# A change to a kernel

A Trainium2 kernel in raw Bass. Each change is traced through the code before it is run; then its result is given, and at the end why.

## The inputs

From the reference program:

~~~python
D_MODEL = 1024
BATCH = 1
SEQ = 512
DEPTH = 2
N_MIXERS = 4
HEAD_DIM = 64
ROPE_THETA = 500000.0
ROT_DIM = HEAD_DIM // 4
Q_BLOCK = 128
A_HEADS = 16
A_KV_HEADS = 4
A_WINDOW = 128
B_HEADS = 16
B_Q_RANK = 384
B_KV_RANK = 256
B_NOPE = 64
B_ROPE = 32
B_V = 64
C_HEADS = 16
C_KV_HEADS = 4
C_CMP_LEN = 32
C_CMP_STRIDE = 16
C_CMP_HIDDEN = 128
C_SEL_LEN = 64
C_N_SEL = 16
C_WINDOW = 512
D_HEADS = 8
D_SUB = 64
M_GROUPS = 4
M_PER_GROUP = 8
M_EXPERTS = M_GROUPS * M_PER_GROUP
M_TOPK = 2
M_HIDDEN = 512
LN_EPS = 1e-5
RMS_EPS = 1e-6
D_MIX = D_MODEL
N_GROUPS = 4
GROUP_WIDTH = D_MIX // N_GROUPS
N_HEADS_GROUP = GROUP_WIDTH // HEAD_DIM
CONF_KERNEL = 31
SHORT_KERNEL = 3
FFN_KERNEL = 3
D_FF = 2816
BLOCK_Q = 128
RET_CHUNK = 128
ROPE_BASE = 10000.0
NORM_EPS = 1e-6
N_IN_SLICES = 12
D_IN = N_IN_SLICES * GROUP_WIDTH
_drawn_inputs = setup_inputs
def setup_inputs(seed=0):
    out = dict(first_inputs(seed))
    for name, value in second_inputs(seed + 1).items():
        if name != "x":
            out[name + "_2"] = value
    return out
def setup_inputs(seed=0):
    import zlib
    import numpy as np
    out = dict(_drawn_inputs(seed))
    spreads = {}
    factors = {'b_q_norm': 7.01, 'b_kv_norm': 3.987, 'conf_dw_b_2': 2.848, 'conf_ln_b_2': 5.999}
    for name, (base, spread) in spreads.items():
        noise = np.random.default_rng([zlib.crc32(name.encode()), seed]).standard_normal(out[name].shape)
        drawn = base * np.exp(spread * noise) if base else spread * noise
        out[name] = jnp.asarray(drawn.astype(out[name].dtype))
    for name, factor in factors.items():
        out[name] = (out[name] * factor).astype(out[name].dtype)
    return out
~~~

## The kernel

This version passes the check below. Parts that the changes do not touch are left out, as marked.

~~~python
import math
from contextlib import ExitStack
import numpy as np
import concourse.bass as bass
from concourse import mybir
F32, BF16, I32, U32 = mybir.dt.float32, mybir.dt.bfloat16, mybir.dt.int32, mybir.dt.uint32
F32R = mybir.dt.float32r
ALU = mybir.AluOpType
ACT = mybir.ActivationFunctionType
AX = mybir.AxisListType
P = 128
SEQ = 512
D = 1024
NT = SEQ // P
ND = D // P
HD = 64
NEG = -1.0e30
DEPTH = 2
ALPHA = (2 * DEPTH) ** 0.25
LN_EPS, RMS_EPS = 1e-5, 1e-6
A_HEADS, A_KV, WINDOW = 16, 4, 128
B_HEADS, B_QR, B_KVR, B_NOPE, B_ROPE, B_V = 16, 384, 256, 64, 32, 64
GROUPS, PER_GROUP, TOPK, HIDDEN = 4, 8, 2, 512
# ... lines 24 to 40 left out
C_ID, C_ONE, C_TRISB, C_TRIRANK, C_BLK, C_RA, C_RB, C_RR = range(0, 1024, 128)
# ... lines 42 to 48 left out
C_END = C_MASKS + P
# ... lines 50 to 60 left out
    for st in starts:
# ... lines 62 to 92 left out
class Stage:
    def __init__(self, nc, name):
        self.nc, self.name, self.ctx, self.sem_ctx, self.sems = nc, name, ExitStack(), ExitStack(), []
    def sem(self, name):
        self.sems.append(self.sem_ctx.enter_context(self.nc.semaphore(f"{self.name}_{name}")))
# ... lines 98 to 111 stand in the diff
class Link:
    def __init__(self, eng, sem):
        self.eng, self.sem, self.n = eng, sem, 0
    def __call__(self, ins):
        self.n += 1
        ins.then_inc(self.sem, 1)
        self.eng.wait_ge(self.sem, self.n)
# ... lines 119 to 123 left out
class Core:
    def __init__(self, nc, a, out):
        self.nc, self.a, self.out, self.stale = nc, a, out, []
        self.resid = nc.alloc_sbuf_tensor("resid", [P, NT, D], F32)
        self.cst = nc.alloc_sbuf_tensor("cst", [P, C_END], F32)
# ... lines 129 to 132 left out
        self.ps = nc.alloc_psum_tensor("ps", [P, 8, 512], F32)
    def attention_buffers(self, st):
        self.hT, self.ring = st.sb("hT", [P, ND, SEQ]), st.sb("ring", [P, 6, 2048])
    def clear_stale(self, eng):
# ... lines 137 to 142 stand in the diff
        self.stale = []
    def const(self, at, n=P):
        return self.cst[:, at:at + n]
    @property
    def ident(self):
# ... lines 148 to 153 left out
    def __init__(self, st, name, shape):
        self.hi, self.lo = st.sb(name + "_hi", shape, F32R), st.sb(name + "_lo", shape, F32R)
# ... lines 156 to 160 left out
    def __init__(self, k, name, at):
        self.nc, self.name, self.at = k.nc, name, at
    def put(self, name, kb, shape, dt=F32):
        end = int(kb * 1024) + math.prod(shape[1:]) * (2 if dt == BF16 else 4)
        assert int(kb * 1024) % 32 == 0 and self.at + end <= self.nc.sbuf_usable_end, (name, self.at + end)
        return self.nc.alloc_sbuf_tensor_at(f"{self.name}_{name}", shape, dt, offset=self.at + int(kb * 1024))
# ... lines 167 to 300 left out
class AfterMix:
    def __init__(self, st, plan, name, gain_kb, small_kb):
        self.gain, self.shift = plan.put(name + "gain", gain_kb, [P, D]), plan.put(name + "shift", gain_kb + 4, [P, D])
        self.stats, self.mv, self.lnv, self.rs, self.eps = plan.row(small_kb, [
            (name + n, shape, F32) for n, shape in (("stats", [P, NT, 2, 6]), ("mv", [P, NT, 2]), ("lnv", [P, NT]), ("rs", [P, NT]), ("eps", [P, 1]))])
        (self.gain_in, self.out_made, self.evacuated, self.counted, self.var_ready, self.logged, self.rooted, self.gained, self.normed) = (
            st.sem(name + n) for n in ("gain_in", "out_made", "evacuated", "counted", "var_ready", "logged", "rooted", "gained", "normed_x"))
    def load_gains(self, k, sp, layer, n):
        sp.dma_start(self.gain[:, :], k.a["ln_g"][layer, n:n + 1, :].to_broadcast([P, D])).then_inc(self.gain_in, 16)
        sp.dma_start(self.shift[:, :], k.a["ln_b"][layer, n:n + 1, :].to_broadcast([P, D])).then_inc(self.gain_in, 16)
    def add(self, k, dve, t, half, bank):
# ... lines 312 to 316 left out
        dve.bn_stats(self.stats[:, t, half, :], part).then_inc(self.counted, 1)
# ... lines 318 to 326 stand in the diff
        act.wait_ge(self.var_ready, t + 1)
        act.activation(self.lnv[:, t:t + 1], self.mv[:, t, 1:2], ACT.Ln, bias=self.eps[:, 0:1]).then_inc(self.logged, 1)
# ... lines 329 to 339 stand in the diff
    def turn(self, k, pe, rt, t):
        pe.wait_ge(self.normed, t + 1)
        if t:
            pe.wait_ge(rt.taken, 2 * t)
        for j in range(ND):
# ... lines 345 to 350 stand in the diff
WIN_UNITS = [(0, 0, 0), (1, 0, 0), (0, 0, 1), (1, 0, 1), (0, 1, 0), (1, 1, 0), (0, 1, 1), (1, 1, 1),
             (2, 0, 0), (2, 0, 1), (2, 1, 0), (2, 1, 1), (3, 0, 0), (3, 0, 1), (3, 1, 0), (3, 1, 1)]
WIN_DONE = [max(u for u, (n, _, _) in enumerate(WIN_UNITS) if n == t) + 1 for t in range(NT)]
def window_layer(k, base, layer, r, weights):
    st = Stage(k.nc, "win")
    plan = Plan(k, "win", base)
    x = plan.split("x", 0, 16, [P, ND, SEQ])
    ring = [plan.split(f"w{n}", 32 + 16 * n, 40 + 16 * n, [P, 2048]) for n in range(3)]
    second_out = plan.split("w_o2", 16, 24, [P, 2048])
    raw = plan.put("raw", 80, [P, 2, 2048])
# ... lines 361 to 368 left out
     expd, normed, turned, turned_kept, mixed, o_hi, o_lo, cleared, chain) = (st.sem(n) for n in (
        "ident_in", "cst_in", "tab_in", "sink_in", "cast", "x_turned", "x_hi", "x_lo", "hi_made", "lo_made", "proj", "v_kept", "bare_kept",
        "rotated", "placed", "scored", "maxed", "expd", "normed", "turned", "turned_kept", "mixed", "o_hi", "o_lo", "cleared", "chain"))
    x_in, loaded = [st.sem(f"x{t}") for t in range(NT)], [st.sem(f"loaded{n}") for n in range(2)]
    a = k.a
    K, V, Q, O = 0, 1, 2, 6
# ... lines 375 to 378 left out
    tile_banks = lambda t: k.ps[:, 2 * t:2 * t + 2, :].rearrange("p b c -> p (b c)")
    by_column = lambda t: tile_banks(t).rearrange("p (j c) -> p j c", j=ND)
    cols = lambda t: slice(t * P, (t + 1) * P)
# ... lines 382 to 444 left out
        def _(pool):
            pool.memset(am.eps[:, :], LN_EPS).then_inc(cleared, 1)
            pool.wait_ge(cleared, 1)
# ... lines 448 to 628 left out
            def split_high(t):
                act.wait_ge(x_turned, t + 1)
                act.activation(x[0][:, :, cols(t)], by_column(t), ACT.Copy).then_inc(x_hi, 1)
            def high(p):
                free = {3: 2, 4: 6, 5: 8, 6: 10, 7: 12, 8: 14, 9: 14}
                if p in free:
                    act.wait_ge(proj, free[p])
                act.wait_ge(loaded[p % 2], loads_of(p))
                act.activation(laid(p, pieces[p][0][:, :]), as_read(p), ACT.Copy).then_inc(hi_made, 1)
# ... lines 638 to 736 left out
            def split_low(t):
                dve.wait_ge(x_hi, t + 1)
                dve.tensor_tensor(x[1][:, :, cols(t)], by_column(t), x[0][:, :, cols(t)].bitcast(F32), ALU.subtract).then_inc(x_lo, 1)
            def low(p):
                dve.wait_ge(hi_made, p + 1)
                hi, lo = pieces[p]
                dve.tensor_tensor(laid(p, lo[:, :]), as_read(p), laid(p, hi[:, :].bitcast(F32)), ALU.subtract).then_inc(lo_made, 1)
# ... lines 744 to 848 left out
class Routes:
    def __init__(self, nc, name):
        self.weight = nc.alloc_sbuf_tensor(f"{name}_weight", [P, TOPK, NT], F32)
        self.take = nc.alloc_sbuf_tensor(f"{name}_take", [P, COLS], I32)
        self.put = nc.alloc_sbuf_tensor(f"{name}_put", [P, COLS], I32)
        self.expert = nc.alloc_sbuf_tensor(f"{name}_expert", [1, COLS], I32)
        self.blocks = nc.alloc_sbuf_tensor(f"{name}_blocks", [1, 1], I32)
        self.rows_in, self.ys_out = nc.alloc_semaphore(f"{name}_rows_in"), nc.alloc_semaphore(f"{name}_ys_out")
        self.x_dram = nc.dram_tensor(f"{name}_x", (SEQ, D), F32, kind="Internal").ap()
        self.y_dram = nc.dram_tensor(f"{name}_y", (SEQ * TOPK * 2, D // 2), F32, kind="Internal").ap()
class ExpertWeights:
    def __init__(self, k, st):
        self.k = k
        more = st.sb("weights", [P, WEIGHT_SETS - 1, 6, 2048])
        sets = [k.ring[:, :, :]] + [more[:, s] for s in range(WEIGHT_SETS - 1)]
        self.gate_up = [[w[:, 2 * m:2 * m + 2, :].rearrange("p s (j c) -> p (s j) c", c=HIDDEN) for m in range(2)] for w in sets]
        self.down = [w[:, 4:6, :].rearrange("p s (j c) -> p (s j) c", c=D) for w in sets]
        self.loaded = [[st.sem(f"loaded{s}_{c}") for c in range(6)] for s in range(WEIGHT_SETS)]
        self.used = [[st.sem(f"used{s}_{c}") for c in range(6)] for s in range(WEIGHT_SETS)]
    def load(self, sp, layer, s, e, before, chunks=range(6)):
# ... lines 869 to 883 left out
        for sems in self.loaded + self.used:
# ... lines 885 to 894 left out
def experts(k, layer, r, weights):
    st = Stage(k.nc, f"moe{layer}")
    xs, xsT = st.sb("xs", [SLOTS, D]), st.sb("xsT", [P, ND, SLOTS])
    silu, hid, hidT, ys = st.sb("silu", [P, 256]), st.sb("hid", [P, 256]), st.sb("hidT", [P, 2, P]), st.sb("ys", [P, 512])
    take, put = st.sb("take", [SLOTS, 1], I32), st.sb("put", [P, 1], I32)
    (take_set, put_set, rows_turned, xsT_kept, silued, hid_kept, hid_turned, hidT_kept, ys_kept, tick_sp, tick_pool, tick_pe, cleared, grown) = (
        st.sem(n) for n in ("take_set", "put_set", "rows_turned", "xsT_kept", "silued", "hid_kept", "hid_turned", "hidT_kept",
                            "ys_kept", "tick_sp", "tick_pool", "tick_pe", "cleared", "grown"))
    rows_in, ys_out = r.rows_in, r.ys_out
    row_of_tile = xs[:, :].rearrange("s (c p j) -> s c j p", c=2, j=4)
    hid_of_tile = hid[:, :].rearrange("s (p j) -> s j p", j=2)
    loaded, used = weights.loaded, weights.used
    count = dict(min_val=1, max_val=MAX_BLOCKS - EXPERTS + 1)
    with k.nc.Block() as block:
# ... lines 909 to 999 left out
        def _(dve):
# ... lines 1001 to 1016 left out
# ... lines 1017 to 1078 stand in the diff
    plan = Plan(k, "lat", base)
# ... lines 1080 to 1086 stand in the diff
    c_q, c_kv = plan.split("c_q", 32, 38, [P, 3, SEQ]), plan.split("c_kv", 74, 172, [P, 2, SEQ])
# ... lines 1088 to 1095 left out
    cm = AfterMix(st, plan, "c", 170, 180.75)
# ... lines 1097 to 1109 stand in the diff
    cuts = (0, 256, 512, B_QR + B_KVR + B_ROPE)
# ... lines 1111 to 1114 left out
    tile_banks = lambda t: k.ps[:, 2 * t:2 * t + 2, :].rearrange("p b c -> p (b c)")
    by_column = lambda t: tile_banks(t).rearrange("p (j c) -> p j c", j=ND)
    cols = lambda t: slice(t * P, (t + 1) * P)
    units = LAT_UNITS
    scale = (B_NOPE + B_ROPE) ** -0.5
# ... lines 1120 to 1132 left out
    whole = lambda p, low: (downs[p] if p < UQ else outs[p - O])[low][:, 0:size(p)]
# ... lines 1134 to 1144 left out
    with k.nc.Block() as block:
        @block.sync
        def _(sp):
            def load(p):
# ... lines 1149 to 1154 left out
                elif p < UKV:
                    src = a["b_w_uq"][0, (p - UQ) * P:(p - UQ + 1) * P, :]
                elif p < O:
                    src = a["b_w_ukv"][0, (p - UKV) * P:(p - UKV + 1) * P, :]
                else:
# ... lines 1160 to 1177 stand in the diff
                sp.dma_start(gains[:, 3:5], a["b_kv_norm"][0].rearrange("(j p) -> p j", p=P)).then_inc(small_in, 16)
            rt.load_router(k, sp, layer)
# ... lines 1180 to 1201 left out
        def _(pool):
            pool.memset(cm.eps[:, :], LN_EPS).then_inc(cleared, 1)
            pool.memset(rms_eps[:, :], RMS_EPS).then_inc(cleared, 1)
            pool.memset(am.eps[:, :], LN_EPS).then_inc(cleared, 1)
            k.clear_stale(pool)
# ... lines 1207 to 1212 stand in the diff
                pe.wait_ge(cm.normed, t + 1)
# ... lines 1214 to 1301 left out
            def out_part(t, e):
# ... lines 1303 to 1312 left out
                for j in range(2 * (e % 4), 2 * (e % 4) + 2):
                    if t == 0 and half == 0 and j % 2 == 0:
                        pe.wait_ge(lo_made, done_of(O + j // 2))
                    ins = split_matmul(pe, k.ps[:, out_bank(t, half), :], [y[:, j, cols(t % 2)] for y in o],
# ... lines 1317 to 1324 stand in the diff
            down_tile(1, slice(0, 2 * P))
            turn_x(3)
            pe.wait_ge(x_lo, NT)
# ... lines 1328 to 1381 left out
        def _(act):
            def split_high(t):
                act.wait_ge(x_turned, t + 1)
# ... lines 1385 to 1391 stand in the diff
                    act.wait_ge(kr_made, 4)
# ... lines 1393 to 1451 left out
            def out_high(u):
                n, g = units[u]
                act.wait_ge(mixed, u + 1)
                if n >= 2:
# ... lines 1456 to 1471 stand in the diff
            high(4)
# ... lines 1473 to 1522 left out
# ... lines 1523 to 1535 stand in the diff
            def low(p):
                dve.wait_ge(hi_made, done_of(p))
                src = raw[:, p % 2, 0:size(p)]
                if split(p):
                    for lo, hi, one in zip(stores(p, 1), stores(p, 0), parts(p, src)):
                        dve.tensor_tensor(lo, one, hi.bitcast(F32), ALU.subtract).then_inc(lo_made, 1)
                else:
                    dve.tensor_tensor(whole(p, 1), src, whole(p, 0).bitcast(F32), ALU.subtract).then_inc(lo_made, 1)
# ... lines 1544 to 1571 left out
            def norms(u):
# ... lines 1573 to 1577 left out
                ins.then_inc(normed, 1)
            def out_low(u):
                n, g = units[u]
# ... lines 1581 to 1600 stand in the diff
            dve.wait_ge(small_in, 32)
# ... lines 1602 to 1657 left out
# ... lines 1658 to 1665 stand in the diff
        (self.proj, self.kept, self.zeroed, self.tables_in, self.decay_in, self.scored, self.z_kept, self.z_exp, self.ln_done, self.sp_done,
# ... lines 1667 to 1672 left out
# ... lines 1673 to 1681 stand in the diff
    plan = Plan(k, "l", k.nc.sbuf_base)
# ... lines 1683 to 1704 left out
    out_gains = [plan.put(f"out_gain{n}", 36 + 4 * n, [P, D]) for n in range(2)]
    end_gains = [plan.put(f"end_gain{n}", 24 + 4 * n, [P, D]) for n in range(2)]
# ... lines 1707 to 1712 stand in the diff
    ring += [tuple(y[:, :] for y in x) for x in outs] + in_w
    ring += [ring[AT_OUT], tuple(y[:, :] for y in second_up)] + [in_w[n % 2] for n in range(2, 2 * STEPS)]
    ring += [(in_w + in_h)[d % 4] for d in range(STEPS - 1)] + [tuple(y[:, :] for y in last_down)]
    views = lambda n, j: [x.rearrange("p (j c) -> p j c", j=j) for x in ring[n]]
    loaded, hi_made, lo_made = [st.sem(f"loaded{n}") for n in range(2)], st.sem("hi_made"), st.sem("lo_made")
    rows_in, par_turned, par_kept, first_gain, end_gain_in, chain, stored, cleared = (
        st.sem(n) for n in ("rows_in", "par_turned", "par_kept", "first_gain", "end_gain_in", "chain", "stored", "cleared"))
    sig = [Signals(st, l) for l in range(DEPTH)]
    opening = Rounds(st, "open", False, True)
# ... lines 1722 to 1724 left out
    index_of = lambda g: order_of_rounds.index(g)
    before_layer = lambda l: ending[l - 1] if l else opening
    n_par = (88, 74, 62)
    a = k.a
    tile_banks = lambda t: k.ps[:, 2 * t:2 * t + 2, :].rearrange("p b c -> p (b c)")
# ... lines 1730 to 1743 left out
    with k.nc.Block() as block:
        @block.sync
        def _(sp):
            def load(l, n):
                m = PIECES * l + n
                src, j = source(l, n)
                if m >= 2:
                    sp.wait_ge(lo_made, m - 1)
                sp.dma_start(raw[:, m % 2, :].rearrange("p (j c) -> p j c", j=j), src).then_inc(loaded[m % 2], 16)
# ... lines 1753 to 1767 left out
            for l in range(DEPTH):
                x = sig[l]
                for n in range(2 if l == 0 else 0, PIECES):
# ... lines 1771 to 1776 stand in the diff
# ... lines 1777 to 1783 left out
            for t in range(NT):
                sp.wait_ge(ending[-1].added, t + 1)
                sp.dma_start(k.out[0, t * P:(t + 1) * P, :], k.resid[:, t, :]).then_inc(stored, 16)
            sp.wait_ge(stored, 16 * NT)
# ... lines 1788 to 1794 stand in the diff
# ... lines 1795 to 1799 left out
        def _(pe):
            def turn(g, t):
                pe.wait_ge(g.scaled, t + 1)
                for j in range(ND):
                    ins = pe.transpose(k.ps[:, 2 * t + j // 4, (j % 4) * P:(j % 4 + 1) * P], xn_of(g)[t % 2][:, j * P:(j + 1) * P], k.ident)
                ins.then_inc(g.turned, 1)
# ... lines 1806 to 1818 left out
            def up_unit(l, i, q, cols):
                whi, wlo = views(AT_UP + 2 * i + q // 2, ND)
                m = q % 2
                for j in range(ND):
# ... lines 1823 to 1836 stand in the diff
            def mixer(l):
                x = sig[l]
                def project(u):
                    s, i = UNITS[u]
                    if i == 0:
                        ready(l, s)
                    if u >= 8:
                        pe.wait_ge(x.kept, u - 7 if u < 10 else u - 1)
                    unit(l, u).then_inc(x.proj, 1)
# ... lines 1846 to 1915 left out
                def ret_mix(p):
                    pe.wait_ge(x.ret_done, 8 * p + 8)
                    pe.wait_ge(x.kept, DONE[RV])
# ... lines 1919 to 1925 stand in the diff
                project(10)
# ... lines 1927 to 2010 left out
            def feed_forward(l):
# ... lines 2012 to 2047 left out
                for t in range(NT):
# ... lines 2049 to 2065 stand in the diff
        @block.scalar
        def _(act):
            def high(l, n):
# ... lines 2069 to 2095 left out
                elif l:
                    act.wait_ge(sig[l - 1].down_used, 4 + 2 * n)
                m = PIECES * l + n
# ... lines 2099 to 2107 stand in the diff
                    act.wait_ge(g.turned, t - 1)
                if g.mix:
                    act.wait_ge(made, t + 1)
# ... lines 2111 to 2118 stand in the diff
                act.wait_ge(g.turned, t + 1)
                act.activation(tile_cols(h.hi, t), by_column(t), ACT.Copy).then_inc(g.h_hi, 1)
            def finish_all(g, made):
# ... lines 2122 to 2129 left out
            def mixer(l):
# ... lines 2131 to 2159 left out
                def inverse_root(dst, src, stat, scale, rsd):
                    act.wait_ge(x.stat, stat)
                    act.activation(dst, src, ACT.Ln, scale=scale, bias=eps[:, 0:1]).then_inc(x.logs, 1)
                    act.wait_ge(x.logs, rsd)
# ... lines 2164 to 2169 stand in the diff
                    keep(2 + i, glu[:, i, CONF_K - 1:])
# ... lines 2171 to 2249 left out
            def feed_forward(l):
                x = sig[l]
                for i in range(STEPS):
# ... lines 2253 to 2265 left out
                    for m in range(2):
                        act.wait_ge(x.product, 2 * i + m + 1)
# ... lines 2268 to 2290 stand in the diff
                high(l, AT_UP)
# ... lines 2292 to 2302 left out
        def _(dve):
            link = Link(dve, chain)
            def low(l, n):
                m = PIECES * l + n
                hi, lo = ring[n]
                dve.wait_ge(hi_made, m + 1)
# ... lines 2309 to 2316 stand in the diff
                r, xn = index_of(g), xn_of(g)[t % 2]
                if g.mix:
# ... lines 2319 to 2325 left out
            def split_low(g, t):
                dve.wait_ge(g.h_hi, t + 1)
                dve.tensor_tensor(tile_cols(h.lo, t), by_column(t), tile_cols(h.hi, t).bitcast(F32), ALU.subtract).then_inc(g.h_lo, 1)
# ... lines 2329 to 2337 left out
            def mixer(l):
# ... lines 2339 to 2373 left out
                def low_of_y(n, dst, src, hi):
                    dve.wait_ge(x.y_high, n + 1)
                    dve.tensor_tensor(dst, src, hi.bitcast(F32), ALU.subtract).then_inc(x.y_low, 1)
# ... lines 2377 to 2382 stand in the diff
                low(l, 4)
# ... lines 2384 to 2414 left out
                decayed(0, 2)
                low(l, 10)
# ... lines 2417 to 2424 stand in the diff
                dve.sem_inc(x.conv_done, 1)
# ... lines 2426 to 2458 left out
            def feed_forward(l):
                x = sig[l]
                for i in range(STEPS):
# ... lines 2462 to 2474 left out
                    for m in range(2):
                        dve.wait_ge(x.act_hi, 2 * i + m + 1)
# ... lines 2477 to 2487 stand in the diff
                low(l, AT_UP + 1)
                dve.wait_ge(sig[l].gains_in, 32)
# ... lines 2490 to 2502 left out
def program(nc, a, out):
    k = Core(nc, a, out)
    routes = [Routes(nc, f"r{layer}") for layer in range(DEPTH)]
# ... lines 2506 to 2509 left out
    window_layer(k, base, 0, routes[0], weights)
    experts(k, 0, routes[0], weights)
# ... lines 2512 to 2519 stand in the diff
# ... lines 2520 to 2533 left out
~~~

## The check

Each version is built for the chip and then run in the instruction-level simulator with its race detector on. The run must end, and the outputs must be finite and agree with the reference within bounds. A version can fail by a data race, a semaphore race, a deadlock, NaN or inf, wrong values, a read of memory that it has not written, or a refusal by the build. The simulator fills memory that was never written with NaN and refuses most reads of bytes that still belong to an earlier tile.

## Change 1, to the kernel above

~~~diff
--- before.py
+++ after.py
@@ -98,14 +98,6 @@
         return self.sems[-1]
     def sb(self, name, shape, dt=F32):
         return self.ctx.enter_context(self.nc.sbuf_tensor(f"{self.name}_{name}", shape, dt))
-    def close(self):
-        with self.nc.Block() as block:
-            @block.gpsimd
-            def _(pool):
-                for s in self.sems:
-                    pool.sem_clear(s)
-        self.ctx.close()
-        self.sem_ctx.close()
     def retire(self, k):
         self.ctx.close()
         k.stale.append(self)
@@ -137,6 +129,26 @@
         for st in self.stale:
             for s in st.sems:
                 eng.sem_clear(s)
+    def sweep(self, loads):
+        sems = [s for st in self.stale for s in st.sems]
+        third = -(-len(sems) // 3)
+        with self.nc.Block() as block:
+            @block.sync
+            def _(sp):
+                loads(sp)
+            @block.gpsimd
+            def _(pool):
+                for s in sems[:third]:
+                    pool.sem_clear(s)
+            @block.vector
+            def _(dve):
+                for s in sems[third:2 * third]:
+                    dve.sem_clear(s)
+            @block.scalar
+            def _(act):
+                for s in sems[2 * third:]:
+                    act.sem_clear(s)
+        self.free_stale()
     def free_stale(self):
         for st in self.stale:
             st.sem_ctx.close()
@@ -318,9 +330,9 @@
         if half:
             dve.wait_ge(self.counted, n + 1)
             dve.bn_aggr(self.mv[:, t, :], self.stats[:, t, :, :]).then_inc(self.var_ready, 1)
-    def stats_of(self, k, dve, t):
+    def stats_of_sum(self, k, dve, t):
         for half in range(2):
-            dve.bn_stats(self.stats[:, t, half, :], k.resid[:, t, half * 512:(half + 1) * 512]).then_inc(self.counted, 1)
+            dve.bn_stats(self.stats[:, t, half, :], k.ps[:, 2 * t + half, :]).then_inc(self.counted, 1)
         dve.wait_ge(self.counted, 2 * t + 2)
         dve.bn_aggr(self.mv[:, t, :], self.stats[:, t, :, :]).then_inc(self.var_ready, 1)
     def root(self, act, t):
@@ -329,11 +341,15 @@
         act.wait_ge(self.logged, t + 1)
         act.activation(self.rs[:, t:t + 1], self.lnv[:, t:t + 1], ACT.Exp, scale=-0.5).then_inc(self.rooted, 1)
     def norm(self, k, dve, t):
-        x = k.resid[:, t, :]
+        self.centre(k, dve, t, k.resid[:, t, :])
+        self.finish(k, dve, t)
+    def centre(self, k, dve, t, src):
         if t == 0:
             dve.wait_ge(self.gain_in, 32)
         dve.wait_ge(self.var_ready, t + 1)
-        dve.scalar_tensor_tensor(x, x, self.mv[:, t, 0:1], self.gain[:, :], ALU.subtract, ALU.mult).then_inc(self.gained, 1)
+        dve.scalar_tensor_tensor(k.resid[:, t, :], src, self.mv[:, t, 0:1], self.gain[:, :], ALU.subtract, ALU.mult).then_inc(self.gained, 1)
+    def finish(self, k, dve, t):
+        x = k.resid[:, t, :]
         dve.wait_ge(self.rooted, t + 1)
         dve.wait_ge(self.gained, t + 1)
         dve.scalar_tensor_tensor(x, x, self.rs[:, t:t + 1], self.shift[:, :], ALU.mult, ALU.add).then_inc(self.normed, 1)
@@ -345,6 +361,32 @@
             ins = pe.transpose(k.ps[:, 4 + j // 4, (j % 4) * P:(j % 4 + 1) * P], k.resid[:, t, j * P:(j + 1) * P], k.ident)
             if j % 4 == 3:
                 ins.then_inc(rt.turned, 1)
+class Collect:
+    def __init__(self, st, plan, rows_kb, diag_kb, before):
+        self.before = before
+        self.rows = [plan.put(f"rows{t}", kb, [P, TOPK, D]) for t, kb in enumerate(rows_kb)]
+        self.diag = plan.put("diag", diag_kb, [P, TOPK, NT, P])
+        self.y_in = [st.sem(f"y{t}") for t in range(NT)]
+        self.spread, self.collected = st.sem("spread"), st.sem("collected")
+    def load(self, sp, t):
+        src = self.before.y_dram.rearrange("(c t p h) d -> t p c (h d)", c=TOPK, p=P, h=2)[t]
+        sp.dma_start(self.rows[t][:, :, :], src).then_inc(self.y_in[t], 16)
+    def diagonals(self, k, act):
+        for t in range(NT):
+            for c in range(TOPK):
+                ins = act.activation(self.diag[:, c, t, :], k.ident, ACT.Copy, scale=self.before.weight[:, c, t:t + 1])
+        ins.then_inc(self.spread, 1)
+    def own(self, k, pe):
+        for t in range(NT):
+            for half in range(2):
+                pe.matmul(k.ps[:, 2 * t + half, :], k.ident, k.resid[:, t, half * 512:(half + 1) * 512], start=True, stop=False)
+    def add(self, k, pe, t):
+        pe.wait_ge(self.spread, 1)
+        pe.wait_ge(self.y_in[t], 16)
+        for half in range(2):
+            for c in range(TOPK):
+                ins = pe.matmul(k.ps[:, 2 * t + half, :], self.diag[:, c, t, :], self.rows[t][:, c, half * 512:(half + 1) * 512], start=False, stop=c == TOPK - 1)
+        ins.then_inc(self.collected, 1)
 def take_turned(k, copy, eng, rt, t, half):
     eng.wait_ge(rt.turned, 2 * t + half + 1)
     copy(rt.hT[:, 4 * half:4 * half + 4, t * P:(t + 1) * P], k.ps[:, 4 + half, :].rearrange("p (j c) -> p j c", j=4)).then_inc(rt.taken, 1)
@@ -1017,62 +1059,6 @@
             for_each_block(dve, n, body)
     k.free_stale()
     st.retire(k)
-def combine(k, layer, r):
-    st = Stage(k.nc, f"comb{layer}")
-    gain, shift, warm = st.sb("gain", [P, D]), st.sb("shift", [P, D]), st.sb("warm", [P, 1])
-    stats, mv, sd, rs = st.sb("stats", [P, NT, 2, 6]), st.sb("mv", [P, NT, 2]), st.sb("sd", [P, NT]), st.sb("rs", [P, NT])
-    y_in = [st.sem(f"y{i}") for i in range(NT)]
-    gain_in, var_ready, sd_ready, summed, counted, gained, shifted, chain = (
-        st.sem(n) for n in ("gain_in", "var", "sd", "summed", "counted", "gained", "shifted", "chain"))
-    rows = k.ring[:, 0:4, :].rearrange("p s (c d) -> p s c d", c=2)
-    y_rows = r.y_dram.rearrange("(c t p h) d -> t p c (h d)", c=TOPK, p=P, h=2)
-    with k.nc.Block() as block:
-        @block.sync
-        def _(sp):
-            for t in range(NT):
-                sp.dma_start(rows[:, t], y_rows[t]).then_inc(y_in[t], 16)
-                if t == 0:
-                    sp.dma_start(gain[:, :], k.a["ln_g"][layer, 1:2, :].to_broadcast([P, D])).then_inc(gain_in, 16)
-                    sp.dma_start(shift[:, :], k.a["ln_b"][layer, 1:2, :].to_broadcast([P, D])).then_inc(gain_in, 16)
-        @block.gpsimd
-        def _(pool):
-            k.clear_stale(pool)
-        @block.vector
-        def _(dve):
-            link = Link(dve, chain)
-            def weigh(t):
-                x = k.resid[:, t, :]
-                dve.wait_ge(y_in[t], 16)
-                link(dve.scalar_tensor_tensor(x, rows[:, t, 0, :], r.weight[:, 0, t:t + 1], x, ALU.mult, ALU.add))
-                dve.scalar_tensor_tensor(x, rows[:, t, 1, :], r.weight[:, 1, t:t + 1], x, ALU.mult, ALU.add).then_inc(summed, 1)
-                dve.wait_ge(summed, t + 1)
-                for h in range(2):
-                    dve.bn_stats(stats[:, t, h, :], x[:, h * 512:(h + 1) * 512]).then_inc(counted, 1)
-                dve.wait_ge(counted, 2 * t + 2)
-                link(dve.bn_aggr(mv[:, t, :], stats[:, t, :, :]))
-                dve.tensor_scalar(sd[:, t:t + 1], mv[:, t, 1:2], LN_EPS, None, ALU.add).then_inc(var_ready, 1)
-            def finish(t):
-                x = k.resid[:, t, :]
-                dve.wait_ge(sd_ready, t + 1)
-                dve.scalar_tensor_tensor(x, x, mv[:, t, 0:1], gain[:, :], ALU.subtract, ALU.mult).then_inc(gained, 1)
-                link(dve.reciprocal(rs[:, t:t + 1], sd[:, t:t + 1]))
-                dve.wait_ge(gained, t + 1)
-                dve.scalar_tensor_tensor(x, x, rs[:, t:t + 1], shift[:, :], ALU.mult, ALU.add).then_inc(shifted, 1)
-            weigh(0)
-            dve.wait_ge(gain_in, 32)
-            for t in range(NT):
-                if t + 1 < NT:
-                    weigh(t + 1)
-                finish(t)
-            dve.wait_ge(shifted, NT)
-        @block.scalar
-        def _(act):
-            act.activation(warm[:, :], k.cst[:, C_ONE:C_ONE + 1], ACT.Sqrt)
-            for t in range(NT):
-                act.wait_ge(var_ready, t + 1)
-                act.activation(sd[:, t:t + 1], sd[:, t:t + 1], ACT.Sqrt).then_inc(sd_ready, 1)
-    k.free_stale()
-    st.close()
 LAT_UNITS = [(n, g) for n in range(NT) for g in range(4)]
 def latent_layer(k, base, layer, before, r, weights):
     st = Stage(k.nc, "lat")
@@ -1080,7 +1066,7 @@
     x = plan.split("x", 0, 16, [P, ND, SEQ])
     downs = [plan.split("d0", 32, 40, [P, 2048]), plan.split("d1", 48, 56, [P, 2048]), plan.split("d2", 64, 69, [P, 1280])]
     raw = plan.put("raw", 80, [P, 2, 2048])
-    rows = plan.put("rows", 112, [P, NT, TOPK, D])
+    cl = Collect(st, plan, (112, 120, 128, 136), 96, before)
     uq = [plan.split("u0", 112, 118, [P, 1536]), plan.split("u1", 124, 130, [P, 1536]), plan.split("u2", 136, 154, [P, 1536])]
     uk, uv = plan.split("uk", 0, 8, [P, 2, D]), plan.split("uv", 48, 56, [P, 2, D])
     c_raw = plan.put("c_raw", 160, [P, 6, SEQ])
@@ -1097,13 +1083,13 @@
     am = AfterMix(st, plan, "m", 170, 181.25)
     rt = Routing(st, plan, hT, 160, 164, 168, 178.5, 174.375)
     gains, nm, sm, rd, rms_eps = plan.row(180.25, [("gains", [P, 5], F32), ("nm", [P, 4], F32), ("sm", [P, 4], F32), ("rd", [P, 4], F32), ("rms_eps", [P, 1], F32)])
-    (tab_in, small_in, fresh, cleared, weighed, hi_made, lo_made, x_turned, x_hi, x_lo, down, c_kept, squared, summed, logged, rooted, scaled, c_hi, c_lo,
+    (tab_in, small_in, fresh, cleared, hi_made, lo_made, x_turned, x_hi, x_lo, down, c_kept, squared, summed, logged, rooted, scaled, c_hi, c_lo,
      up, bare_kept, rotated, placed, kr_made, q_kept, k_kept, v_kept, scored, maxed, expd, normed, turned, turned_kept, mixed, o_hi, o_lo, chain) = (
         st.sem(n) for n in (
-            "tab_in", "small_in", "fresh", "cleared", "weighed", "hi_made", "lo_made", "x_turned", "x_hi", "x_lo", "down", "c_kept", "squared", "summed",
+            "tab_in", "small_in", "fresh", "cleared", "hi_made", "lo_made", "x_turned", "x_hi", "x_lo", "down", "c_kept", "squared", "summed",
             "logged", "rooted", "scaled", "c_hi", "c_lo", "up", "bare_kept", "rotated", "placed", "kr_made", "q_kept", "k_kept", "v_kept", "scored",
             "maxed", "expd", "normed", "turned", "turned_kept", "mixed", "o_hi", "o_lo", "chain"))
-    y_in, loaded = [st.sem(f"y{t}") for t in range(NT)], [st.sem(f"loaded{n}") for n in range(2)]
+    loaded = [st.sem(f"loaded{n}") for n in range(2)]
     a = k.a
     DOWN, UQ, UKV, O = 0, 3, 6, 8
     size = lambda p: (2048, 2048, 1280, 1536, 1536, 1536, 2048, 2048, 2048, 2048, 2048, 2048)[p]
@@ -1160,18 +1146,15 @@
                     src = a["b_w_o"][0, (p - O) * 2 * P:(p - O + 1) * 2 * P, :].rearrange("(j p) c -> p j c", p=P)
                     dst = dst.rearrange("p (j c) -> p j c", j=2)
                 sp.dma_start(dst, src).then_inc(loaded[p % 2], 16)
-            def y_tile(t):
-                y_rows = before.y_dram.rearrange("(c t p h) d -> t p c (h d)", c=TOPK, p=P, h=2)
-                sp.dma_start(rows[:, t], y_rows[t]).then_inc(y_in[t], 16)
             def keep_rows(t):
                 sp.wait_ge(am.normed, t + 1)
                 sp.dma_start(r.x_dram[t * P:(t + 1) * P, :], k.resid[:, t, :]).then_inc(rt.x_out, 16)
-            y_tile(0)
+            cl.load(sp, 0)
             cm.load_gains(k, sp, layer - 1, 1)
-            y_tile(1)
+            cl.load(sp, 1)
             load(0)
-            y_tile(2)
-            y_tile(3)
+            cl.load(sp, 2)
+            cl.load(sp, 3)
             load(1)
             with k.nc.allow_non_contiguous_dma(reason="640 gains, one to a partition"):
                 sp.dma_start(gains[:, 0:3], a["b_q_norm"][0].rearrange("(j p) -> p j", p=P)).then_inc(small_in, 16)
@@ -1207,6 +1190,9 @@
             weights.clear(pool)
             pool.sem_inc(fresh, 1)
             pool.wait_ge(cleared, 3)
+            for p in range(2):
+                pool.wait_ge(hi_made, p + 1)
+                pool.tensor_tensor(whole(p, 1), raw[:, p, :], whole(p, 0).bitcast(F32), ALU.subtract).then_inc(lo_made, 1)
         @block.tensor
         def _(pe):
             def turn_x(t):
@@ -1317,8 +1303,13 @@
                                        [y[:, (j % 2) * D + half * 512:(j % 2) * D + (half + 1) * 512] for y in outs[j // 2]], j == 0, j == ND - 1)
                 if e % 4 == 3:
                     ins.then_inc(am.out_made, 1)
+            cl.own(k, pe)
+            cl.add(k, pe, 0)
+            cl.add(k, pe, 1)
             turn_x(0)
+            cl.add(k, pe, 2)
             turn_x(1)
+            cl.add(k, pe, 3)
             pe.wait_ge(x_lo, 2)
             down_tile(0, slice(0, 2 * P))
             turn_x(2)
@@ -1385,7 +1376,7 @@
                 act.activation(x[0][:, :, cols(t)], by_column(t), ACT.Copy).then_inc(x_hi, 1)
             def high(p):
                 if p in (UQ, UQ + 1, UQ + 2):
-                    act.wait_ge(weighed, NT)
+                    act.wait_ge(cl.collected, NT)
                 elif p == UKV:
                     act.wait_ge(down, 6)
                 elif p in (O, O + 1):
@@ -1456,16 +1447,17 @@
                     act.wait_ge(am.out_made, 2 * (n - 1))
                 act.activation(o[0][:, 2 * g:2 * g + 2, cols(n % 2)], k.ps[:, 6, 0:2 * P].rearrange("p (i q) -> p i q", i=2), ACT.Copy).then_inc(o_hi, 1)
             act.preload_act_table_set("natural_log_exp_and_others")
+            cl.diagonals(k, act)
             act.wait_ge(cleared, 3)
             cm.root(act, 0)
             high(0)
             cm.root(act, 1)
             split_high(0)
+            high(1)
+            split_high(1)
             cm.root(act, 2)
-            split_high(1)
-            high(1)
+            split_high(2)
             cm.root(act, 3)
-            split_high(2)
             split_high(3)
             high(2)
             high(3)
@@ -1523,13 +1515,9 @@
         @block.vector
         def _(dve):
             link = Link(dve, chain)
-            def weigh(t):
-                y = k.resid[:, t, :]
-                dve.wait_ge(y_in[t], 16)
-                link(dve.scalar_tensor_tensor(y, rows[:, t, 0, :], before.weight[:, 0, t:t + 1], y, ALU.mult, ALU.add))
-                dve.scalar_tensor_tensor(y, rows[:, t, 1, :], before.weight[:, 1, t:t + 1], y, ALU.mult, ALU.add).then_inc(weighed, 1)
-                dve.wait_ge(weighed, t + 1)
-                cm.stats_of(k, dve, t)
+            def stats(t):
+                dve.wait_ge(cl.collected, t + 1)
+                cm.stats_of_sum(k, dve, t)
             def split_low(t):
                 dve.wait_ge(x_hi, t + 1)
                 dve.tensor_tensor(x[1][:, :, cols(t)], by_column(t), x[0][:, :, cols(t)].bitcast(F32), ALU.subtract).then_inc(x_lo, 1)
@@ -1581,20 +1569,23 @@
                 dve.wait_ge(o_hi, u + 1)
                 at = o[1][:, 2 * g:2 * g + 2, cols(n % 2)], o[0][:, 2 * g:2 * g + 2, cols(n % 2)].bitcast(F32)
                 dve.tensor_tensor(at[0], k.ps[:, 6, 0:2 * P].rearrange("p (i q) -> p i q", i=2), at[1], ALU.subtract).then_inc(o_lo, 1)
-            weigh(0)
-            weigh(1)
-            cm.norm(k, dve, 0)
-            weigh(2)
-            cm.norm(k, dve, 1)
-            low(0)
+            stats(0)
+            cm.centre(k, dve, 0, tile_banks(0))
+            cm.finish(k, dve, 0)
+            stats(1)
+            cm.centre(k, dve, 1, tile_banks(1))
+            cm.finish(k, dve, 1)
             split_low(0)
-            weigh(3)
-            cm.norm(k, dve, 2)
+            stats(2)
+            cm.centre(k, dve, 2, tile_banks(2))
             split_low(1)
-            cm.norm(k, dve, 3)
-            low(1)
+            cm.finish(k, dve, 2)
+            stats(3)
+            cm.centre(k, dve, 3, tile_banks(3))
             split_low(2)
+            cm.finish(k, dve, 3)
             split_low(3)
+            dve.wait_ge(lo_made, 2)
             low(2)
             low(3)
             low(4)
@@ -1658,8 +1649,8 @@
 class Rounds:
     def __init__(self, st, name, mix, norm):
         self.mix, self.norm = mix, norm
-        self.squared, self.biased, self.rooted, self.added, self.scaled, self.turned, self.h_hi, self.h_lo = (
-            st.sem(f"{name}_{n}") for n in ("squared", "biased", "rooted", "added", "scaled", "turned", "h_hi", "h_lo"))
+        self.squared, self.rooted, self.added, self.scaled, self.turned, self.h_hi, self.h_lo = (
+            st.sem(f"{name}_{n}") for n in ("squared", "rooted", "added", "scaled", "turned", "h_hi", "h_lo"))
         self.step = mix + norm
 class Signals:
     def __init__(self, st, l):
@@ -1673,9 +1664,9 @@
         (self.gains_in, self.first_out, self.out_made, self.up_made, self.evacuated, self.convolved, self.silued, self.product, self.act_hi,
          self.act_lo, self.down_used, self.down_made) = (st.sem(f"{n}{l}") for n in (
             "gains_in", "first_out", "out_made", "up_made", "evacuated", "convolved", "silued", "product", "act_hi", "act_lo", "down_used", "down_made"))
-def second_block(k):
+def second_block(k, before):
     st = Stage(k.nc, "l")
-    par, eps = st.sb("par", [P, DEPTH, 3, P]), st.sb("eps", [P, 1])
+    par, eps, ln_eps = st.sb("par", [P, DEPTH, 3, P]), st.sb("eps", [P, 1]), st.sb("ln_eps", [P, 1])
     ss, sd, rs = (st.sb(n, [P, 5, 2, NT]) for n in ("ss", "sd", "rs"))
     h, w = Split(st, "h", [P, ND, SEQ]), Split(st, "w", [P, 2, 2048])
     raw = st.sb("raw", [P, 2, 2048])
@@ -1707,6 +1698,14 @@
     out_xn = [plan.put("out_xn0", 32, [P, D]), plan.put("out_xn1", 92.3125, [P, D])]
     end_xn = [plan.put(f"end_xn{n}", 90.5 + 4 * n, [P, D]) for n in range(2)]
     rows = plan.put("rows", 32, [P, DEPTH, 3, P])
+    cl = Collect(st, plan, (36, 44, 68, 76), 24, before)
+    cm = AfterMix(st, plan, "c", 0, 84)
+    def first_loads(sp):
+        cl.load(sp, 0)
+        cm.load_gains(k, sp, DEPTH - 1, 1)
+        for t in range(1, NT):
+            cl.load(sp, t)
+    k.sweep(first_loads)
     in_w = [(w.hi[:, n, :], w.lo[:, n, :]) for n in range(2)]
     in_h = [tuple(y[:, 4 * n:4 * n + 4, :].rearrange("p a s -> p (a s)") for y in (h.hi, h.lo)) for n in range(2)]
     ring = [tuple(y[:, :] for y in x) for x in first] + [in_w[n % 2] for n in range(2, N_SLICES)]
@@ -1771,6 +1770,7 @@
                     load(l, n)
                     if n == 3:
                         sp.wait_ge(x.proj, DONE[CONV])
+                        sp.wait_ge(par_turned, DEPTH)
                         sp.dma_start(tables[:, :, :], a["k_roper"]).then_inc(x.tables_in, 16)
                         sp.dma_start(decay[:, :, :], a["k_decay"]).then_inc(x.decay_in, 16)
                     if n == AT_OUT:
@@ -1788,7 +1788,12 @@
         @block.gpsimd
         def _(pool):
             pool.memset(eps[:, :], RMS_EPS).then_inc(cleared, 1)
-            pool.wait_ge(cleared, 1)
+            pool.memset(ln_eps[:, :], LN_EPS).then_inc(cleared, 1)
+            pool.wait_ge(cleared, 2)
+            for n in range(2):
+                hi, lo = ring[n]
+                pool.wait_ge(hi_made, n + 1)
+                pool.tensor_tensor(lo, raw[:, n, :], hi.bitcast(F32), ALU.subtract).then_inc(lo_made, 1)
             for l in range(DEPTH):
                 zeroed = sig[l].zeroed
                 pool.wait_ge(sig[l].proj, DONE[CONV])
@@ -1823,14 +1828,14 @@
                     ins = split_matmul(pe, k.ps[:, up_bank(i, q), cols], [x[:, j, m * P:(m + 1) * P] for x in (whi, wlo)],
                                        (h.hi[:, j, cols], h.lo[:, j, cols]), j == 0, j == ND - 1)
                 return ins
-            def in_halves(l, g, one, piece, made):
+            def in_halves(l, g, one, piece, made, turns=((), (), (3,), ())):
                 pe.wait_ge(g.h_lo, 2)
                 for q in range(4):
                     if q % 2 == 0:
                         ready(l, piece + q // 2)
                     one(q, slice(0, 2 * P))
-                    if q == 2:
-                        turn(g, 3)
+                    for t in turns[q]:
+                        turn(g, t)
                 pe.wait_ge(g.h_lo, NT)
                 for q in range(4):
                     one(q, slice(2 * P, SEQ)).then_inc(made, 1)
@@ -1919,7 +1924,10 @@
                     if p:
                         pe.wait_ge(x.ro_kept, 1)
                     pair_mix(p, 7, wr[2 * p:2 * p + 2], 1, x.ret_mixed)
-                for u in range(4, 9):
+                project(4)
+                project(5)
+                pe.wait_ge(par_kept, DEPTH)
+                for u in range(6, 9):
                     project(u)
                 sb_first(0)
                 project(9)
@@ -2049,17 +2057,21 @@
                     rest(t)
                     if l + 1 < DEPTH and t:
                         turn(ending[l], t - 1)
-            pe.wait_ge(rows_in, DEPTH * 11 * 16)
-            for l in range(DEPTH):
-                for s in range(3):
-                    ins = pe.transpose(k.ps[:, 6 + l, s * P:s * P + n_par[s]], rows[0:n_par[s], l, s, :], k.cst[0:n_par[s], C_ID:C_ID + n_par[s]])
-                ins.then_inc(par_turned, 1)
+            def turn_parameters():
+                pe.wait_ge(rows_in, DEPTH * 11 * 16)
+                for l in range(DEPTH):
+                    for s in range(3):
+                        ins = pe.transpose(k.ps[:, 6 + l, s * P:s * P + n_par[s]], rows[0:n_par[s], l, s, :], k.cst[0:n_par[s], C_ID:C_ID + n_par[s]])
+                    ins.then_inc(par_turned, 1)
+            cl.own(k, pe)
+            for t in range(NT):
+                cl.add(k, pe, t)
             turn(opening, 0)
             turn(opening, 1)
-            turn(opening, 2)
-            pe.wait_ge(par_kept, 2)
             for l in range(DEPTH):
-                in_halves(l, before_layer(l), lambda q, cols: unit(l, q, cols), 0, sig[l].proj)
+                in_halves(l, before_layer(l), lambda q, cols: unit(l, q, cols), 0, sig[l].proj, *([((), (2,), (), (3,))] if l == 0 else []))
+                if l == 0:
+                    turn_parameters()
                 mixer(l)
                 project_out(l)
                 feed_forward(l)
@@ -2099,9 +2111,9 @@
                 act.wait_ge(loaded[m % 2], 16 * (m // 2 + 1))
                 act.activation(ring[n][0], raw[:, m % 2, :], ACT.Copy).then_inc(hi_made, 1)
             def root(g, n, t):
-                v = g.step * t + n + 1
-                act.wait_ge(g.biased, v)
-                act.activation(sd[:, index_of(g), n, t:t + 1], sd[:, index_of(g), n, t:t + 1], ACT.Sqrt).then_inc(g.rooted, 1)
+                r, v = index_of(g), g.step * t + n + 1
+                act.wait_ge(g.squared, v)
+                act.activation(sd[:, r, n, t:t + 1], ss[:, r, n, t:t + 1], ACT.Sqrt, scale=1.0 / D, bias=eps[:, 0:1]).then_inc(g.rooted, 1)
             def finish(g, t, made):
                 junk, r = xn_of(g)[t % 2], index_of(g)
                 if t >= 2 and g.norm:
@@ -2111,8 +2123,7 @@
                     act.activation(junk[:, :], tile_banks(t), ACT.Square, accum_out=ss[:, r, 0, t:t + 1]).then_inc(g.squared, 1)
                     root(g, 0, t)
                 if g.norm:
-                    if g.mix:
-                        act.wait_ge(g.added, t + 1)
+                    act.wait_ge(g.added if g.mix else cm.normed, t + 1)
                     act.activation(junk[:, :], k.resid[:, t, :], ACT.Square, accum_out=ss[:, r, g.mix, t:t + 1]).then_inc(g.squared, 1)
                     root(g, int(g.mix), t)
             def split_high(g, t):
@@ -2164,6 +2175,8 @@
                     act.activation(dst, dst, ACT.Exp, scale=-0.5).then_inc(x.rsd, 1)
                 high(l, 2)
                 high(l, 3)
+                if l == 0:
+                    keep_parameters()
                 for i in range(2):
                     keep(i, gate[:, i, :], ACT.Sigmoid)
                 for i in range(2):
@@ -2268,23 +2281,31 @@
                         act.activation(act_t[0][:, 2 * i + m, :], conv_of(m), ACT.Copy).then_inc(x.act_hi, 1)
                 for d in range(2, STEPS):
                     high(l, AT_DOWN + d)
+            def keep_parameters():
+                for l in range(DEPTH):
+                    act.wait_ge(par_turned, l + 1)
+                    for s in range(3):
+                        ins = act.activation(par[:, l, s, 0:n_par[s]], k.ps[:, 6 + l, s * P:s * P + n_par[s]], ACT.Copy)
+                    ins.then_inc(par_kept, 1)
+            def deviation(t):
+                act.wait_ge(cm.var_ready, t + 1)
+                act.activation(cm.lnv[:, t:t + 1], cm.mv[:, t, 1:2], ACT.Sqrt, bias=ln_eps[:, 0:1]).then_inc(cm.logged, 1)
+            cl.diagonals(k, act)
+            act.wait_ge(cleared, 2)
+            deviation(0)
+            finish(opening, 0, None)
+            deviation(1)
+            split_high(opening, 0)
+            finish(opening, 1, None)
             high(0, 0)
+            deviation(2)
+            split_high(opening, 1)
             high(0, 1)
-            finish(opening, 0, None)
-            finish(opening, 1, None)
-            for l in range(DEPTH):
-                act.wait_ge(par_turned, l + 1)
-                for s in range(3):
-                    ins = act.activation(par[:, l, s, 0:n_par[s]], k.ps[:, 6 + l, s * P:s * P + n_par[s]], ACT.Copy)
-                ins.then_inc(par_kept, 1)
-            split_high(opening, 0)
             finish(opening, 2, None)
-            split_high(opening, 1)
+            deviation(3)
+            split_high(opening, 2)
             finish(opening, 3, None)
-            split_high(opening, 2)
             split_high(opening, 3)
-            act.wait_ge(par_kept, DEPTH)
-            act.wait_ge(cleared, 1)
             for l in range(DEPTH):
                 x = sig[l]
                 mixer(l)
@@ -2309,8 +2330,6 @@
                 dve.tensor_tensor(lo, raw[:, m % 2, :], hi.bitcast(F32), ALU.subtract).then_inc(lo_made, 1)
             def inverse_root(g, n, t):
                 v, r = g.step * t + n + 1, index_of(g)
-                dve.wait_ge(g.squared, v)
-                dve.tensor_scalar(sd[:, r, n, t:t + 1], ss[:, r, n, t:t + 1], 1.0 / D, RMS_EPS, ALU.mult, ALU.add).then_inc(g.biased, 1)
                 dve.wait_ge(g.rooted, v)
                 link(dve.reciprocal(rs[:, r, n, t:t + 1], sd[:, r, n, t:t + 1]))
             def finish(g, t):
@@ -2377,6 +2396,7 @@
                 low(l, 2)
                 low(l, 3)
                 dve.wait_ge(x.kept, 4)
+                dve.wait_ge(par_kept, DEPTH)
                 dve.wait_ge(x.zeroed, 2)
                 link(dve.tensor_tensor(glu[:, :, CONF_K - 1:], glu[:, :, CONF_K - 1:], gate[:, :, :], ALU.mult))
                 taps(8)
@@ -2417,8 +2437,8 @@
                 taps(6)
                 decayed(1, 0)
                 decayed(1, 1)
+                decayed(1, 2)
                 low(l, 11)
-                decayed(1, 2)
                 taps(8)
                 assert done_taps[0] == len(TAPS)
                 dve.wait_ge(x.tapped, len(TAPS))
@@ -2477,11 +2497,32 @@
                         dve.tensor_tensor(act_t[1][:, 2 * i + m, :], conv_of(m), act_t[0][:, 2 * i + m, :].bitcast(F32), ALU.subtract).then_inc(x.act_lo, 1)
                 for d in range(2, STEPS):
                     low(l, AT_DOWN + d)
-            low(0, 0)
-            low(0, 1)
+            def stats(t):
+                dve.wait_ge(cl.collected, t + 1)
+                cm.stats_of_sum(k, dve, t)
+                cm.centre(k, dve, t, tile_banks(t))
+            def normed(t):
+                dve.wait_ge(cm.logged, t + 1)
+                dve.reciprocal(cm.rs[:, t:t + 1], cm.lnv[:, t:t + 1]).then_inc(cm.rooted, 1)
+                cm.finish(k, dve, t)
+            stats(0)
+            normed(0)
+            stats(1)
             dve.wait_ge(first_gain, 16)
-            finish_all(opening)
-            dve.wait_ge(par_kept, DEPTH)
+            finish(opening, 0)
+            normed(1)
+            split_low(opening, 0)
+            stats(2)
+            finish(opening, 1)
+            split_low(opening, 1)
+            normed(2)
+            stats(3)
+            finish(opening, 2)
+            split_low(opening, 2)
+            normed(3)
+            finish(opening, 3)
+            split_low(opening, 3)
+            dve.wait_ge(lo_made, 2)
             for l in range(DEPTH):
                 mixer(l)
                 low(l, AT_UP)
@@ -2512,8 +2553,7 @@
     latent_layer(k, base, 1, routes[0], routes[1], weights)
     experts(k, 1, routes[1], weights)
     first.retire(k)
-    combine(k, 1, routes[1])
-    second_block(k)
+    second_block(k, routes[1])
 INPUTS = ["x", "a_w_in", "a_sinks", "a_w_o", "b_w_down", "b_q_norm", "b_kv_norm", "b_w_uq", "b_w_ukv", "b_w_o",
           "moe_w_group", "moe_w_expert", "moe_w_gate", "moe_w_up", "moe_w_down", "ln_g", "ln_b",
           "norm_mix_pre_2", "norm_mix_post_2", "norm_ffn_pre_2", "norm_ffn_post_2", "w_in_2", "conf_dw_w_2", "conf_dw_b_2",
~~~

### Trace

1. Hunks, in order.
- `Stage.close` goes. `Core.sweep` is added: SP loads, and three engines clear the stale semaphores.
- `stats_of` becomes `stats_of_sum`, reading `k.ps[:, 2*t+half]`. `norm` splits into `centre` and `finish`.
- `Collect` is new: rows, `diag`, `y_in`, `spread`, `collected`, and PE sums in banks 2t and 2t+1.
- `combine` is deleted.
- `latent_layer`: rows by `cl` at 112, 120, 128, 136, and `diag` at 96. `weighed` goes. Pool makes low pieces 0 and 1. The PE, ACT and DVE openings are reordered.
- `second_block`: `biased` goes, `ln_eps` comes, `cl`/`cm` are placed and the sweep runs. The parameter transposes move behind the first projections. Pool makes low 0 and 1. The ACT and DVE openings are rewritten, and `decayed(1, 2)` moves before `low(l, 11)`.

2. Collect arithmetic. `own` multiplies by `k.ident` with `start=True` in each of the 8 banks. `add` follows with `start=False`, for c=0 and c=1, in the same bank. The lhsT is a diagonal of weights, so its transpose is itself and the sum is resid + w0·y0 + w1·y1. No bank holds two groups, so no flag clearing crosses groups; the Trainium skill's PSUM page gives the bank × quadrant as the cleared region. Operands are fp32 in SBUF, N=512 is one bank.

3. Do the diagonals reach PE complete? Eight activations run, and the last increments `spread`. ScalarE's queue is strict FIFO, and PE waits `spread` 1. Rows are covered by `y_in[t]` 16.

4. `centre` takes one PSUM tensor (`tile_banks(t)`), with gain and mean in SBUF: legal on VectorE, which may take one PSUM tensor input. It overwrites `resid[t]`, which `own` reads. `collected` t+1 rises on a later matmul, and matmuls complete in order, so the read precedes the write.

5. Latent order by hand. PE: own, add0, add1, turn0, add2, turn1, add3, x_lo 2, down(0), turn2, down(1), turn3. DVE: stats0, centre0, finish0 needs `rooted` 1, and ACT's `root(0)` needs `var_ready` 1 and, ahead of it, `cleared` 3 from Pool. finish1 needs `root(1)`, after `high(0)`, which needs a load alone. split_low(0) needs `split_high(0)`, needing turn0, needing `normed` 1: met. stats(2) needs `collected` 3, issued behind turn0: met.

6. Middle and last trips. split_low(1) needs ACT `high(1)`, `split_high(1)`, turn1: met. finish(2) needs `root(2)`, behind `split_high(1)`: met. stats(3) needs add3, behind turn1: met. split_low(2) needs turn2, behind down(0), which needs x_lo 2 and Pool's low 0. `split_high(2)` precedes `root(3)` on ACT, and DVE puts split_low(2) before finish(3): no cycle. turn3 needs `normed` 4 and down(1) needs low 0, both supplied.

7. Could down(0) or down(1) overwrite sums waiting in banks 4 to 7? Their bank lines are left out. The old order kept x tile 2 in banks 4 and 5 across down(1), and turned tile 3 into banks 6 and 7 after both, so the unchanged routine's outputs sit in banks 0 to 3. Tiles 0 and 1 are drained by `x_lo` 2.

8. `lo_made` has two writers now. Pool raises it to 1 and 2, after `hi_made` 1 and 2. DVE has `dve.wait_ge(lo_made, 2)` before `low(2)`, so its increments follow Pool's two, and no wait can be met by one engine's increment in place of the other's. Raw slot 0 is reloaded only after the low piece is counted. Pool's operands are all SBUF. `uq` over rows 112 to 144 waits `cl.collected` NT, which follows the last row read.

9. Sweep. `cl` and `cm` semaphores exist before the stale ones are freed, so they are distinct; the others come after `free_stale`. Clears stand in a Block of their own. The row DMAs may outlive that Block, but `y_in` and `gain_in` are waited on at use.

10. Second block space: `cm` gains 0–8 KiB, `diag` 24–28, `rows` 32–35, row tiles 36–52 and 68–84, `cm` small from 84. These are disjoint. The place of `first` and the choice of the opening's `xn` are left out. `ln_eps` adds a few bytes.

11. Second opening. DVE: stats0, normed0 (`logged` 1 from `deviation(0)`), stats1, finish0 (`rooted` 1), normed1 (`deviation(1)`), split_low0 (turn0), stats2, finish1, split_low1, normed2, stats3, finish2, split_low2, normed3, finish3, split_low3. ACT's `finish(1)` needs `cm.normed` 2, given before split_low0 blocks. `split_high(2)` needs turn2, which PE issues after q=1, with h_lo 2 and low piece 0 there. `finish(3)` needs `normed` 4, behind split_low(2): met. turn3 follows q=3, needing piece 1 from Pool: ACT's `high(0, 1)` is earlier. No cycle.

12. Removed `biased`: ACT now waits `squared` before reading `ss`, with bias `eps` after `cleared` 2. DVE waits `rooted`. Scale 1/D and the square root match the old formula. `deviation` gives sqrt(var+eps), and DVE's reciprocal makes `rs`. DVE's read of the normed `resid` is ordered through `cm.normed`, `squared`, `rooted`.

13. Parameters. Banks 6 and 7 hold x tile 3 until `h_lo` NT, waited inside `in_halves`. The transposes follow, and `par_kept` is waited before `project(6)`. Are units 4 and 5 in those banks? The mapping is left out, but units 4 to 7 run without a `kept` wait, and the new wait sits exactly before unit 6, which fits banks 4 and 5. The `decay` load over `rows` gains `par_turned`. Pool's zeroing after `DONE[CONV]` has no such wait; its addresses are left out.

14. ACT loses its own `par_kept` wait. DVE waits `par_kept` before taps, so ACT work that follows DVE's convolution is ordered. Other ACT uses of `par` are left out. ACT's `keep_parameters` needs only PE, which has finished `in_halves` by then.

15. `decayed(1, 2)` before `low(l, 11)`: would ACT need load 13, thus `lo_made` 12, first? ACT's order there is left out, and nothing printed closes a cycle.

16. Weighing. No printed line gives a fault. The riskiest new access is `turn_parameters` into banks 6 and 7, closed by `pe.wait_ge(g.h_lo, NT)` before and `pe.wait_ge(par_kept, DEPTH)` after. Residual risk lies in unseen overlaps with `rows`, in ACT's use of `par`, and in the moved `decayed`. The forecast is a pass.

Verdict before the run: it passes the check (chance of passing: 80 in 100).

### Result

The version failed with a data race.

~~~text
RaceCondition: Single-core race (core 0)
WRITE(l_end_xn0_7165) without proper synchronization with prior op READ(l_end_xn0_7165) which is DVE instruction #1572, but this WRITE is only synchronized with DVE instructions through #1569.
Prior Instruction I-16373 : DVE TensorTensor wait:S[l_chain]>=168 out=[dt.float32@resid_set:[[4096, 128], [1, 1024]]] in=[dt.float32@resid_set:[[4096, 128], [1, 1024]], dt.float32@l_end_xn0_7165_set:[[1024, 128], [1, 1024]]] op=AluOpType.add  update:S[l_end1_added]++1
Current Instruction I-14814 : ACT Activation wait:S[l_down_made1]>=3 out=[dt.float32@l_end_xn0_7165_set:[[1024, 128], [1, 1024]], dt.float32@l_ss_set+34:[[40, 128], [1, 1]]] in=[dt.float32@ps_set+2048:[[4096, 128], [1, 1024]], 0, 1, 0] func=ActivationFunctionType.Square  update:S[l_end1_squared]++1
~~~

## Trying a fix

In the last ending round, ACT's `Square` writes `l_end_xn0` as `junk`. Its wait `l_down_made1>=3` is `made` at t + 1, so t is 2. DVE instruction #1572, the add that raises `l_end1_added`, still reads that buffer for tile 0; ACT is ordered only through #1569. `finish` waits for `turned` before reusing a buffer only under `g.norm`, and the last round lacks it. Before the change, `root` at tile 1 waited for `biased` 2, which DVE likely issued behind the tile 0 add. The line `act.wait_ge(g.squared, v)` replaced that with ACT's own count, so step 12 missed an ordering. ACT must wait for tile t - 2's add. `added` at t - 1 says exactly that and covers both buffers, while norm rounds keep `turned`.

~~~diff
--- before.py
+++ after.py
@@ -2117,6 +2117,6 @@
             def finish(g, t, made):
                 junk, r = xn_of(g)[t % 2], index_of(g)
-                if t >= 2 and g.norm:
-                    act.wait_ge(g.turned, t - 1)
+                if t >= 2:
+                    act.wait_ge(g.turned if g.norm else g.added, t - 1)
                 if g.mix:
                     act.wait_ge(made, t + 1)
~~~

Tile 2 now waits for `added` 1 and tile 3 for `added` 2, so the adds have read both buffers before they are rewritten. DVE's add of tile t - 2 needs only roots that ACT issued earlier, so no cycle should arise. Rounds with a norm are unchanged, and no semaphore or space is added. The remaining risk is another ordering lost with `biased`, or wrong values, seen only after this stop. A pass is likely. Chance of passing: 88 in 100.

The patched version passed the check.

The pass confirms that the new wait closes the race; nothing was run on a chip. The patch cures the fault, because tile 2 and tile 3 now wait for the adds of tiles 0 and 1. It keeps `biased` removed and gives up only the unsafe overlap; rounds with a norm wait as before. The try marked as likely its reading of DVE's left-out order. That reading is supported, not shown: the version before the change passed, and `biased` is the only wait of ACT's ending rounds that the change removed.

## Why change 1 failed

The deciding rule is in the Trainium skill's overview: engines run unsynchronised unless a semaphore stands between them. What protected the buffer before the change was the removed `act.wait_ge(g.biased, v)`, which DVE raised, and VectorE's queue is in order. A count that ACT raises itself tells it nothing of DVE. A chip could let ACT overwrite values before DVE adds them, giving wrong output on an unlucky schedule (not run).

The trace in hindsight. Step 12 stopped short at "Removed `biased`: ACT now waits `squared` before reading `ss`". The quoted words are true, but the step checked only the data that passes through `ss`, `sd`, `rs` and the normed `resid`, but not the reuse of the buffer `junk`. It did not ask what else the removed wait protected.

The printed code showed where to look. `xn_of(g)[t % 2]` alternates two buffers, the `turned` wait is conditional on `g.norm`, and `if l + 1 < DEPTH and t:` before `turn(ending[l], t - 1)` shows that the last ending round is not turned there. Tracing ACT's `finish` for t = 2 in a round with mix and no norm leaves only `made` 3 before the Square, and the message shows ACT ordered only through DVE instruction #1569.

Step 11 traced only the opening, where `g.norm` holds and `turned` is waited. Step 16's "No printed line gives a fault" is false for the same reason. The patched version adds the missing wait and keeps the rest of the change.

To carry over. When a cross-engine wait is removed, or replaced by one on another semaphore such as one that the waiting engine raises itself, list every buffer whose reuse the old wait also ordered, and trace the first reuse trip for each mode of a shared routine, including modes whose explicit guard is switched off.
